# A change to a kernel

A Trainium2 kernel in Tile. Each change is traced through the code before it is run; then its result is given, and at the end why.

## The inputs

From the reference program:

~~~python
D_MODEL = 2048
BATCH = 1
SEQ = 256
DEPTH = 1
EPS = 1e-6
SSD_WIDTH = D_MODEL // 2
SSD_HEAD_DIM = 64
SSD_HEADS = SSD_WIDTH // SSD_HEAD_DIM
SSD_GROUPS = 2
SSD_STATE = 128
SSD_CONV = 4
SSD_CHUNK = 128
ATT_WIDTH = D_MODEL - SSD_WIDTH
ATT_HEAD_DIM = 128
ATT_HEADS = ATT_WIDTH // ATT_HEAD_DIM
ATT_KV_HEADS = 4
IDX_HEADS = 16
IDX_HEAD_DIM = 64
IDX_TOPK_MAX = 256
Q_BLOCK = 128
D_FF = 4 * D_MODEL
MIX_WIDTH = SSD_WIDTH + ATT_WIDTH
DT_COL_SCALE = 0.1
N_Z = SSD_WIDTH
N_BC = SSD_GROUPS * SSD_STATE
CONV_CH = SSD_WIDTH + 2 * N_BC
N_DT = SSD_HEADS
N_Q = ATT_HEADS * ATT_HEAD_DIM
N_KV = ATT_KV_HEADS * ATT_HEAD_DIM
N_QI = IDX_HEADS * IDX_HEAD_DIM
N_KI = IDX_HEAD_DIM
N_WI = IDX_HEADS
IN_SIZES = (N_Z, CONV_CH, N_DT, N_Q, N_KV, N_KV, N_QI, N_KI, N_WI)
IN_WIDTH = N_Z + CONV_CH + N_DT + N_Q + 2 * N_KV + N_QI + N_KI + N_WI
NSA_HEADS = 8
NSA_KV_GROUPS = 2
NSA_HPG = NSA_HEADS // NSA_KV_GROUPS
NSA_HEAD_DIM = 128
NSA_WIDTH = NSA_HEADS * NSA_HEAD_DIM
def setup_inputs(seed=0):
    out = dict(first_inputs(seed))
    for name, value in second_inputs(seed + 1).items():
        if name != "x":
            out[name + "_2"] = value
    return out
def setup_inputs(seed=0):
    import zlib
    import numpy as np
    out = dict(_drawn_inputs(seed))
    spreads = {}
    factors = {'conv_b': 6.872,
     'g_ssd': 4.369,
     'g_q': 8.0,
     'g_k': 8.0,
     'g_kidx': 4.367,
     'g_mlp': 3.142,
     'ln1_w_2': 8.0,
     'cmp_pe_k_2': 114.632,
     'cmp_pe_v_2': 145.752,
     'cmp_w1_k_2': 2.863,
     'cmp_w2_k_2': 3.009,
     'gdn_norm_w_2': 23.385,
     'ln2_w_2': 17.614,
     'ln_f_w_2': 21.956,
     'rel_table_2': 20.045}
    for name, (base, spread) in spreads.items():
        noise = np.random.default_rng([zlib.crc32(name.encode()), seed]).standard_normal(out[name].shape)
        drawn = base * np.exp(spread * noise) if base else spread * noise
        out[name] = jnp.asarray(drawn.astype(out[name].dtype))
    for name, factor in factors.items():
        out[name] = (out[name] * factor).astype(out[name].dtype)
    return out
~~~

## The kernel

This version passes the check below. Parts that the changes do not touch are left out, as marked.

~~~python
import math
from contextlib import ExitStack
import numpy as np
import concourse.bass as bass
import concourse.tile as tile
from concourse import mybir
F32 = mybir.dt.float32
F32R = mybir.dt.float32r
BF16 = mybir.dt.bfloat16
AF = mybir.ActivationFunctionType
OP = mybir.AluOpType
AX = mybir.AxisListType
BIG = 1e30
SENT = -3e38
EPS = 1e-6
def shape_constants():
    p = np.arange(128)[:, None]
    j = np.arange(128)[None, :]
    same = (p // 64) == (j // 64)
    parts = {
        "ident": p == j,
        "utri": p <= j,
# ... lines 23 to 42 left out
    cols, off, at = [], 0, {}
    for k, a in parts.items():
        a = a.astype(np.float32)
        at[k] = (off, a.shape[1])
# ... lines 47 to 49 left out
def build(ctx, tc, I, out, tap=None, upto=99):
    nc = tc.nc
    V, S, G, PE = nc.vector, nc.scalar, nc.gpsimd, nc.tensor
    tap = tap or (lambda *a: None)
    _, at = shape_constants()
    cst = ctx.enter_context(tc.tile_pool(name="cst", bufs=1))
    stp = ctx.enter_context(tc.tile_pool(name="stp", bufs=3))
    whp = ctx.enter_context(tc.tile_pool(name="whp", bufs=4))
    wlp = ctx.enter_context(tc.tile_pool(name="wlp", bufs=4))
    sb = ctx.enter_context(tc.tile_pool(name="sb", bufs=1))
    sm = ctx.enter_context(tc.tile_pool(name="sm", bufs=2))
    pp = ctx.enter_context(tc.tile_pool(name="pp", bufs=2, space=bass.MemoryType.PSUM))
    drp = ctx.enter_context(tc.tile_pool(name="drp", bufs=1, space=bass.MemoryType.DRAM))
    NP, N4, N2, N1 = 7, 17, 16, 5
    def sp(shape, dt=F32, name="sp"):
        return sb.tile(shape, dt, name=name, tag="sp", bufs=NP)
    def s4(shape, dt=F32, name="s4"):
        return sb.tile(shape, dt, name=name, tag="s4", bufs=N4)
    def s2(shape, dt=F32, name="s2"):
        return sb.tile(shape, dt, name=name, tag="s2", bufs=N2)
    def s1(shape, dt=F32, name="s1"):
        return sb.tile(shape, dt, name=name, tag="s1", bufs=N1)
    def tiny(shape, name, bufs=2):
        return sm.tile(shape, F32, name=name, bufs=bufs)
    def psum(kind, shape):
        return pp.tile(shape, F32, name=kind, bufs=2)
    def tok(a):
        return a.rearrange("(t p) d -> p t d", p=128)
    def x_panels():
        return [sp([128, 2, 512], name=f"X{p}") for p in range(4)]
    x_dram = tok(I["x"][0])
    def rows_in(name, parts, eng=nc.scalar):
        t = s2([128, 128], name=name)
        r = 0
        for ap, n in parts:
            eng.dma_start(t[r:r + n, :], ap)
            r += n
        return t
    def vec(name, n):
        a = I[name]
        a = a[0] if len(a.shape) == 2 else a
        return a.rearrange("(k p) -> k p", p=128), n
    def load_x(p):
        x = sp([128, 2, 512], name=f"X{p}")
        nc.sync.dma_start(x, x_dram[:, :, p * 512:(p + 1) * 512])
        return x
    X = [load_x(0)]
    g_in = rows_in("P0", [vec("g_mix", 16)], nc.sync)
    idt = cst.tile([128, 128], F32, name="idt")
    nc.scalar.dma_start(idt, I["consts"][:, :128])
    ident = idt
    C = cst.tile([128, at["hot"][0] - 128], F32, name="C")
    def const(name):
        o, n = at[name]
        return C[:, o - 128:o - 128 + n]
    utri = const("utri")
    ones = cst.tile([128, 128], F32, name="ones")
    V.memset(ones, 1.0)
    mhalf = cst.tile([128, 32], F32, name="mhalf")
    V.memset(mhalf, -0.5)
    warm = cst.tile([128, 1], F32, name="warm")
    S.activation(warm, mhalf[:, :1], AF.Exp)
    def rows(name, parts, r, t=None):
        t = rows_in(name, parts) if t is None else t
        ps = psum("tp", [128, 512])
        PE.transpose(ps[:, :r], t[:r, :], ident[:r, :r])
        o = cst.tile([128, r], F32, name=name + "T")
        V.tensor_copy(o, ps[:, :r])
        return o
    g_mix = rows("P0", None, 16, g_in)
    def b3(ap, n):
        return ap[:, :, None].to_broadcast([ap.shape[0], ap.shape[1], n])
    def mid(ap, n):
        return ap[:, None, :].to_broadcast([ap.shape[0], n, ap.shape[1]])
    def rstd(ss, inv, name, post=None):
        n = ss.shape[1]
        v = tiny([128, n], "rv" + str(n))
        V.tensor_scalar(v, ss, inv, EPS, op0=OP.mult, op1=OP.add)
        r = tiny([128, n], name)
        G.tensor_tensor(r, v, mhalf[:, :n], op=OP.pow)
        if post:
            V.tensor_scalar(r, r, post, None, op0=OP.mult)
        return r
    junk = cst.tile([128, 512], BF16, name="junk")
    def sumsq(dst, src):
        S.activation(junk[:, :src.shape[-1]], src, AF.Square, accum_out=dst)
    def split(ps, hi, lo, gain=None):
        S.activation(hi, ps, AF.Copy, scale=1.0 if gain is None else gain)
        if gain is None:
            V.tensor_tensor(lo, ps, hi.bitcast(F32), op=OP.subtract)
        else:
            V.scalar_tensor_tensor(lo, ps, gain, hi.bitcast(F32), op0=OP.mult, op1=OP.subtract)
    def quarter(name):
        return s4([128, 4, 256], F32R, name + "h"), s4([128, 4, 256], F32R, name + "l")
    def at_k(act):
        return lambda kt: tuple(a[:, kt % 4, :] for a in act[kt // 4])
    def panel(w, r0, KT, c0, n, lhs, order=None, before=None, tail=0):
        ps = [psum(f"mm{t}", [128, 512]) for t in range(2)]
        order = list(order if order is not None else range(KT))
        first, last = order[0], order[-1]
        kc = 4
        late = []
        def mms(t, kt, wa, wb):
            xh, xl = lhs(kt)
            sl = slice(t * 128, t * 128 + 128)
            PE.matmul(ps[t][:, :n], xh[:, sl], wa, start=kt == first, stop=False)
            PE.matmul(ps[t][:, :n], xh[:, sl], wb, start=False, stop=False)
            PE.matmul(ps[t][:, :n], xl[:, sl], wa, start=False, stop=kt == last)
        for i in range(0, len(order), kc):
# ... lines 159 to 161 left out
            s = stp.tile([128, 2048], F32, name="wst")
            nc.sync.dma_start(s[:, :kc * n].rearrange("p (k n) -> p k n", k=kc),
                              w[r0 + k0 * 128:r0 + (k0 + kc) * 128, c0:c0 + n].rearrange("(k p) n -> p k n", p=128))
            for h in range(2):
                a = whp.tile([128, 1024], F32R, name="whi")
                b = wlp.tile([128, 1024], F32R, name="wlo")
# ... lines 168 to 170 left out
                for kk in range(2):
# ... lines 172 to 174 left out
                    if i + 2 * h + kk < len(order) - tail:
                        mms(1, kt, wa, wb)
                    else:
                        late.append((1, kt, wa, wb))
        for m in late:
            mms(*m)
        return ps
    SPAIRS = (2, 4, 6)
    turn = [0]
    def two_forms():
        f = s4([128, 2, 512], name="ff")
        return f[:, 0].rearrange("p (k t c) -> p k t c", k=2, t=2), f[:, 1].rearrange("p (f c) -> p f c", f=4)
    def a_forms(f, forms, j):
        sf = f[1]
        f = f[0]
        V.tensor_tensor(sf[:, 0], f[:, 0, 1], f[:, 1, 1], op=OP.add)
        V.tensor_tensor(sf[:, 2], f[:, 0, 0], f[:, 0, 1], op=OP.subtract)
        V.tensor_tensor(sf[:, 1], sf[:, 0], f[:, 0, 0], op=OP.subtract)
        V.tensor_tensor(sf[:, 3], f[:, 1, 0], sf[:, 1], op=OP.subtract)
        sh, sl = s2([128, 4, 128], F32R, "sfh"), s2([128, 4, 128], F32R, "sfl")
        split(flat(sf), flat(sh), flat(sl))
        forms[j] = sh, sl
    def forms_of(act, pairs):
        forms = {}
        for j in pairs:
            f = two_forms()
            k0 = 2 * (j % 2)
            h, l = (flat(a[:, k0:k0 + 2]).bitcast(F32) for a in act[j // 2])
            V.tensor_tensor(f[0].rearrange("p k t c -> p (k t c)"), h, l, op=OP.add)
            a_forms(f, forms, j)
        return forms
    def wide(w, r0, c0, lhs, forms, order=range(8)):
        ka, kb = (("mm0", "mm1"), ("tp", "sx"))[::1 - 2 * (turn[0] % 2)]
        turn[0] += 1
        B = {}
        for k, names in zip((ka[0], ka[1], kb[0], kb[1]), (("P2", "P3"), ("P4", "E"), ("P1", "P5"), ("P6", "P7"))):
            for b in names:
                B[b] = psum(k, [128, 512])
        ns = len(forms)
        left = {b: 3 * ns + (0 if b in ("P1", "P5", "P6", "P7") else 6 * (8 - ns)) for b in B}
        left["E"] = 6 * (8 - ns)
        total = dict(left)
        def mm(b, x, y):
            PE.matmul(B[b], x, y, start=left[b] == total[b], stop=left[b] == 1)
            left[b] -= 1
        def product(b, xh, xl, wa, wb):
            mm(b, xh, wa)
            mm(b, xh, wb)
            mm(b, xl, wa)
        def parts(src, n=1024):
            a = whp.tile([128, 1024], F32R, name="whi")
            b = wlp.tile([128, 1024], F32R, name="wlo")
            S.activation(a[:, :n], src, AF.Copy)
            V.tensor_tensor(b[:, :n], src, a[:, :n].bitcast(F32), op=OP.subtract)
            return [(a[:, o:o + 512], b[:, o:o + 512]) for o in range(0, n, 512)]
        for j in order:
            s = stp.tile([128, 2048], F32, name="wst")
            nc.sync.dma_start(s.rearrange("p (k n) -> p k n", k=2),
                              w[r0 + j * 256:r0 + j * 256 + 256, c0:c0 + 1024].rearrange("(k p) n -> p k n", p=128))
            if j not in forms:
                for kk in range(2):
                    xh, xl = lhs(2 * j + kk)
                    wl = parts(s[:, kk * 1024:(kk + 1) * 1024])[::-1]
                    for i, l, b in ((0, 1, "P3"), (1, 1, "E"), (0, 0, "P2"), (1, 0, "P4")):
                        h = slice(i * 128, i * 128 + 128)
                        product(b, xh[:, h], xl[:, h], *wl[l])
                continue
            t13 = sp([128, 2, 512], name="t13")
            V.tensor_tensor(t13, s.rearrange("p (k l n) -> p k l n", k=2, l=2)[:, :, 0],
                            s[:, :1024].rearrange("p (l n) -> p l n", l=2)[:, ::-1], op=OP.subtract)
            t24 = sp([128, 2, 512], name="t24")
            V.tensor_tensor(t24[:, 0], s[:, 1024:1536], t13[:, 0], op=OP.subtract)
            V.tensor_tensor(t24[:, 1], s[:, 1536:], t24[:, 0], op=OP.subtract)
            (a1h, a1l), (a2h, a2l) = lhs(2 * j), lhs(2 * j + 1)
            m1, m2 = slice(0, 128), slice(128, 256)
            sh, sl = forms[j]
            def sums(n):
                return sh[:, n - 1], sl[:, n - 1]
            w11, w22 = parts(s[:, 512:1536])
            product("P1", a1h[:, m1], a1l[:, m1], *w11)
            product("P3", *sums(4), *w22)
            u1, u3 = parts(flat(t13))
            product("P5", *sums(1), *u1)
            product("P7", *sums(3), *u3)
            u2, u4 = parts(flat(t24))
            product("P6", *sums(2), *u2)
            product("P4", a2h[:, m2], a2l[:, m2], *u4)
            (w21,) = parts(s[:, 1536:], 512)
            product("P2", a2h[:, m1], a2l[:, m1], *w21)
        return B, ka
    def shared(B):
        p1, u2, u4, v = (s2([128, 512], name=n) for n in ("cp1", "cu2", "cu4", "cv"))
        S.activation(p1, B["P1"], AF.Copy)
        V.tensor_tensor(u2, B["P6"], p1, op=OP.add)
        V.tensor_tensor(u4, B["P5"], u2, op=OP.add)
        V.tensor_tensor(u2, B["P7"], u2, op=OP.add)
        V.tensor_tensor(v, B["P5"], u2, op=OP.add)
        return ((0, 1, u4, B["P3"]), (1, 1, v, B["E"]), (0, 0, p1, B["P2"]), (1, 0, u2, B["P4"]))
    def store_cols(ps, c0, n, r, segs):
        for lo, hi, dst in segs:
            a, b = max(lo, c0), min(hi, c0 + n)
            if a < b:
                for t in range(2):
                    S.activation(dst(t)[:, a - lo:b - lo], ps[t][:, a - c0:b - c0], AF.Copy, scale=r[:, t:t + 1])
    def both(tile_):
        return lambda t: tile_[:, t]
    def cols(start, total, parts):
        base = total // parts // 2 * 2
        sizes = [base] * parts
        left = total - base * parts
        i = 0
        while left > 0:
            step = min(2, left)
            sizes[i] += step
            left -= step
            i += 1
        o = []
        for z in sizes:
            o.append((start, z))
            start += z
        return o
    def x_to_act(x, q, gain, forms=None, p=0):
        for k0 in range(0, 4, 2):
            ps = psum("tp", [128, 512]).rearrange("p (k t c) -> p k t c", k=2, t=2)
            for kk in range(2):
                for t in range(2):
                    PE.transpose(ps[:, kk, t, :], x[:, t, (k0 + kk) * 128:(k0 + kk + 1) * 128], ident)
            if forms is not None and 2 * p + k0 // 2 in SPAIRS:
                f = two_forms()
                for kk in range(2):
                    S.activation(f[0][:, kk], ps[:, kk], AF.Copy, scale=gain[:, k0 + kk:k0 + kk + 1])
                f_to_act(f, q, k0, forms, 2 * p + k0 // 2)
                continue
            for kk in range(2):
                k = k0 + kk
                split(ps[:, kk].rearrange("p t c -> p (t c)"), q[0][:, k], q[1][:, k], gain[:, k:k + 1])
    def f_to_act(f, q, k0, forms, j):
        fv = f[0].rearrange("p k t c -> p (k t c)")
        split(fv, flat(q[0][:, k0:k0 + 2]), flat(q[1][:, k0:k0 + 2]))
        a_forms(f, forms, j)
    def x_rstd(ssx, name):
        ss = tiny([128, 2], "ssr")
        V.tensor_reduce(ss, ssx, axis=AX.X, op=OP.add)
        return rstd(ss, 1.0 / 2048, name)
    def flat(ap):
        return ap.rearrange("p k c -> p (k c)")
    def add_blocks(B, P):
        out_ = shared(B)
        for i, l, part, bank in out_:
            x = X[2 * P + 1 - l][:, i]
            V.tensor_tensor(x, part, x, op=OP.add)
        for i, l, part, bank in out_:
            x = X[2 * P + 1 - l][:, i]
            V.tensor_tensor(x, bank, x, op=OP.add)
    def ffn(act, forms, w_up, w_down, r, after, tail=0):
        for s_ in range(4):
            hT, hforms = [], {}
            for P in range(2):
                B, tags = wide(w_up, 0, s_ * 2048 + P * 1024, at_k(act), forms)
                us = {}
                for i, l, part, bank in shared(B):
                    V.tensor_tensor(part, bank, part, op=OP.add)
                    S.activation(part, part, AF.Relu, scale=r[:, i:i + 1])
                    S.activation(part, part, AF.Square)
                    us[i, l] = part
                for l in (1, 0):
                    q = quarter("hT")
                    p = len(hT)
                    hT.append(q)
                    for k0 in range(0, 4, 2):
                        pt = psum(tags[k0 // 2], [128, 512])
                        pv = pt.rearrange("p (k t c) -> p k t c", k=2, t=2)
                        for kk in range(2):
                            for t in range(2):
                                c = (k0 + kk) * 128
                                PE.transpose(pv[:, kk, t, :], us[t, l][:, c:c + 128], ident)
                        j = 2 * p + k0 // 2
                        if j in SPAIRS:
                            f = two_forms()
                            S.activation(f[0].rearrange("p k t c -> p (k t c)"), pt, AF.Copy)
                            f_to_act(f, q, k0, hforms, j)
                        else:
                            split(pt, flat(q[0][:, k0:k0 + 2]), flat(q[1][:, k0:k0 + 2]))
            for P in range(2):
                if (s_, P) == (3, 1):
                    for p in (2, 3):
                        ps = panel(w_down, s_ * 2048, 16, p * 512, 512, at_k(hT), tail=tail if p == 3 else 0)
                        for t in range(2):
                            V.tensor_tensor(X[p][:, t], ps[t], X[p][:, t], op=OP.add)
                            after(p, t)
                    continue
                B, _ = wide(w_down, s_ * 2048, P * 1024, at_k(hT), hforms)
                add_blocks(B, P)
                if s_ == 3:
                    for p in range(2):
                        for t in range(2):
                            after(p, t)
    ssx = tiny([128, 2, 4], "ssx", bufs=2)
    xn = []
    def next_x(p):
        if p > 0:
            X.append(load_x(p))
        q = quarter("xn")
        x_to_act(X[p], q, g_mix[:, 4 * p:4 * p + 4])
        xn.append(q)
        for t in range(2):
            sumsq(ssx[:, t, p:p + 1], X[p][:, t])
    w_in = I["w_in"][0]
    QI = [sp([128, 1024], name=f"QI{t}") for t in range(2)]
    KW = tiny([128, 2, 80], "KW", bufs=1)
    r = None
    for c0, n in cols(4624, 1104, 3):
        ps = panel(w_in, 0, 16, c0, n, at_k(xn), before=next_x if r is None else None)
# ... lines 388 to 391 left out
    P1 = rows("P1", [vec("g_mlp", 16), vec("ln1_w_2", 16), vec("ln2_w_2", 16),
                     vec("g_ssd", 8), vec("conv_b", 12), vec("g_q", 1), vec("g_k", 1),
                     vec("gdn_norm_w_2", 1), (I["cmp_pe_k_2"][0], 32)], 103)
    g_mlp, g_ln1, g_ln2 = (P1[:, 16 * i:16 * i + 16] for i in range(3))
# ... lines 396 to 399 left out
    P2 = rows("P2", [(I["conv_w"][0].rearrange("j (k p) -> (j k) p", p=128), 48),
                     (I["cmp_pe_v_2"][0], 32)], 80)
    conv_w, pe_v = P2[:, 0:48], P2[:, 48:80]
    P3 = rows("P3", [(I["conv_w_2"][0].rearrange("j (k p) -> (j k) p", p=128), 96)], 96)
    g_ki = cst.tile([128, 1], F32, name="g_ki")
# ... lines 405 to 407 left out
    V.tensor_scalar(conv_w, conv_w, 0.5, None, op0=OP.mult)
    V.tensor_scalar(conv_b, conv_b, 0.5, None, op0=OP.mult)
    V.tensor_scalar(P3, P3, 0.5, None, op0=OP.mult)
    V.tensor_scalar(g_q, g_q, 128 ** -0.5, None, op0=OP.mult)
    def bcast_row(name, n, cols):
        t = cst.tile([128, n], F32, name="b_" + name)
        a = I[name]
        nc.scalar.dma_start(t, bass.AP(tensor=a.tensor, offset=a.offset, ap=[[0, 128], [1, n]]))
        return t
# ... lines 417 to 428 left out
    KD = s1([128, 2, 128], name="KD")
# ... lines 430 to 432 left out
    ps = psum("tp", [128, 512])
# ... lines 434 to 441 left out
        ps = psum("tp", [128, 512])
# ... lines 443 to 479 left out
        V.tensor_tensor(sel, sel, cm, op=OP.add)
# ... lines 481 to 485 left out
    DT = tiny([128, 2, 16], "DT", bufs=1)
    for c0, n in cols(2560, 2064, 5):
        ps = panel(w_in, 0, 16, c0, n, at_k(xn))
# ... lines 489 to 491 left out
        def tmp(k):
            return tiny([128, n], f"{name}{k}", bufs=1)
        ax, e, d, s2_, p = tmp(0), tmp(1), tmp(2), tmp(3), tmp(4)
        V.scalar_tensor_tensor(ax, x, -1.0, x, op0=OP.mult, op1=OP.max)
        S.activation(e, ax, AF.Exp, scale=-1.0)
        V.tensor_scalar(d, e, 2.0, None, op0=OP.add)
        V.reciprocal(d, d)
        V.tensor_tensor(e, e, d, op=OP.mult)
        V.tensor_tensor(s2_, e, e, op=OP.mult)
# ... lines 501 to 503 left out
        V.scalar_tensor_tensor(p, p, 1.0, e, op0=OP.add, op1=OP.mult)
        V.tensor_scalar(ax, x, 0.0, None, op0=OP.max)
        V.scalar_tensor_tensor(dst, p, 2.0, ax, op0=OP.mult, op1=OP.add)
    dts = tiny([128, 2, 16], "dts", bufs=1)
    V.tensor_tensor(DT, DT, mid(dt_bias, 2), op=OP.add)
    softplus(dts.rearrange("p t h -> p (t h)"), DT.rearrange("p t h -> p (t h)"), 32, "sp1")
    adt = tiny([128, 2, 16], "adt", bufs=1)
    V.tensor_tensor(adt, dts, mid(neg_a, 2), op=OP.mult)
# ... lines 512 to 514 left out
    ps = psum("sx", [128, 512])
# ... lines 516 to 535 left out
    for src, dst, gain, nh in ((lambda t: K1[:, t], [kT], g_k, 4), (lambda t: Q1[t], qT, g_q, 8)):
        for j in range(0, nh, 2):
# ... lines 538 to 542 left out
            S.activation(flat(dst[j // 4][:, j % 4:j % 4 + 2]), ps, AF.Copy, scale=gain)
    def softmax_rows(P, ps, bias, nh, nk, guard=False, gate=None, scale=None):
        if scale is None:
            V.tensor_tensor(P, ps, bias, op=OP.add)
# ... lines 547 to 550 left out
        V.tensor_reduce(nm, P, axis=AX.X, op=OP.max, negate=True)
# ... lines 552 to 561 left out
        V.tensor_tensor(P, P, b3(su, nk), op=OP.mult)
    yatt = [quarter("yatt") for _ in range(2)]
    for g in range(4):
        Ps = []
        for t in range(2):
# ... lines 567 to 571 left out
            P = s2([128, 512], name=f"P{t}")[:, :2 * nk].rearrange("p (e c) -> p e c", e=2)
# ... lines 573 to 575 left out
        ps = psum("tp", [128, 512])
# ... lines 577 to 582 left out
        ps = psum("tp", [128, 512])
# ... lines 584 to 586 left out
        ps = psum("sx", [128, 512])
# ... lines 588 to 592 left out
        k0 = 2 * (g % 2)
# ... lines 594 to 617 left out
        V.scalar_tensor_tensor(acc, th, 1.0, acc, op0=OP.add, op1=OP.mult)
        return acc
    def to_tokens(src, t):
        ps = psum("tp", [128, 512])
        for c in range(4):
            PE.transpose(ps[:, c * 128:(c + 1) * 128], src[:, c, t * 128:(t + 1) * 128], ident)
        return ps
    def v8(ap):
        return ap.rearrange("p (h d) -> p h d", d=64)
    xsd, xdt = [], []
    BC = None
    for p in range(3):
        ps = panel(w_in, 0, 16, 1024 + 512 * p, 512, at_k(xn))
# ... lines 631 to 642 left out
        else:
            BC = xc
    Y = xsd
    ps = psum("tp", [128, 512])
# ... lines 647 to 650 left out
    for t in range(2):
        for g in range(2):
# ... lines 653 to 656 left out
            MT = []
            for q in range(2):
                ps = psum("sx", [128, 512])
                E = s2([128, 4, 128], name="E")
# ... lines 661 to 675 left out
            if t == 1:
# ... lines 677 to 680 left out
                ST = s2([128, 512], name="ST")
                S.activation(ST, ps, AF.Copy)
                ps = psum("sx", [128, 512])
                PE.matmul(ps, BC[:, 2 + g, 128:256], ST, start=True, stop=True)
                yo = s2([128, 512], name="yo")
                V.tensor_tensor(v8(yo), v8(ps), b3(ea[:, 8 * g:8 * g + 8], 64), op=OP.mult)
                V.tensor_tensor(Yg, Yg, yo, op=OP.add)
    def silu_cols(ps, t, n, rh, dst):
        S.activation(dst, ps[t][:, :n], AF.Tanh, scale=rh[:, t:t + 1])
        V.scalar_tensor_tensor(dst, dst, 1.0, ps[t][:, :n], op0=OP.add, op1=OP.mult)
    yssd = []
    rh = tiny([128, 2], "rh")
    V.tensor_scalar(rh, r, 0.5, None, op0=OP.mult)
    for g in range(2):
        ps = panel(w_in, 0, 16, 512 * g, 512, at_k(xn))
        ssg = tiny([128, 2], "ssg")
        z = sp([128, 2, 512], name="z")
# ... lines 698 to 706 left out
            V.tensor_scalar(Yg, Yg, rg[:, t:t + 1], None, op0=OP.mult)
        yssd.append(quarter("yssd"))
        x_to_act(Y[g], yssd[g], g_ssd[:, 4 * g:4 * g + 4])
    mix = yssd + yatt
    xn = []
    ssx = tiny([128, 2, 4], "ssx", bufs=2)
    def x_done(p, xn, gain, ssx, xforms):
        q = quarter("xn")
        x_to_act(X[p], q, gain[:, 4 * p:4 * p + 4], xforms, p)
        xn.append(q)
        for t in range(2):
            sumsq(ssx[:, t, p:p + 1], X[p][:, t])
    X = x_panels()
    xforms = {}
    for p in range(4):
        nc.scalar.dma_start(X[p], x_dram[:, :, p * 512:(p + 1) * 512])
    for p in range(2):
        ps = panel(I["w_out"][0], 0, 16, p * 512, 512, at_k(mix), order=list(range(8, 16)) + list(range(8)))
        for t in range(2):
            V.tensor_tensor(X[p][:, t], ps[t], X[p][:, t], op=OP.add)
        x_done(p, xn, g_mlp, ssx, xforms)
    add_blocks(wide(I["w_out"][0], 0, 1024, at_k(mix), forms_of(mix, (6, 0, 2)), (4, 5, 6, 7, 0, 1, 2, 3))[0], 1)
    for p in (2, 3):
        x_done(p, xn, g_mlp, ssx, xforms)
    r = x_rstd(ssx, "r2")
    x2 = []
    ssx2 = tiny([128, 2, 4], "ssx", bufs=2)
    xsave = drp.tile([128, 4, 2, 512], F32, name="xsave")
    def after1(p, t):
        sumsq(ssx2[:, t, p:p + 1], X[p][:, t])
        if t == 1:
            q = quarter("x2")
            x_to_act(X[p], q, g_ln1[:, 4 * p:4 * p + 4])
            x2.append(q)
            nc.scalar.dma_start(xsave[:, p], X[p])
    ffn(xn, xforms, I["w_up"][0], I["w_down"][0], r, after1)
    if upto == 2:
        for p in range(4):
            nc.sync.dma_start(tok(out[0])[:, :, p * 512:(p + 1) * 512], X[p])
        return
    xn = x2
    r = x_rstd(ssx2, "r3")
    rh = tiny([128, 2], "rh")
    V.tensor_scalar(rh, r, 0.5, None, op0=OP.mult)
    w_in2 = I["w_in_2"][0]
    Z2 = [sp([128, 1024], name=f"Z2{t}") for t in range(2)]
    AB = tiny([128, 2, 16], "AB", bufs=1)
    zcols = cols(5656, 1040, 3)
    def z_panel(c0, n):
        ps = panel(w_in2, 0, 16, c0, n, at_k(xn))
        nz = min(n, 6680 - c0)
        for t in range(2):
            silu_cols(ps, t, nz, rh, Z2[t][:, c0 - 5656:c0 - 5656 + nz])
        store_cols(ps, c0, n, r, [(6680, 6696, both(AB))])
    z_panel(*zcols[2])
    gl = tiny([128, 2, 8], "gl", bufs=1)
# ... lines 763 to 765 left out
    V.tensor_tensor(gl, gl, mid(neg_a2, 2), op=OP.mult)
    beta = tiny([128, 2, 8], "beta", bufs=1)
    S.activation(beta, AB[:, :, 8:16], AF.Tanh, scale=0.5)
    V.tensor_scalar(beta, beta, 0.5, 0.5, op0=OP.mult, op1=OP.add)
# ... lines 770 to 775 left out
        ps = psum("sx", [128, 512])
# ... lines 777 to 787 left out
    lv = const("lv")
    def hd(ap):
        return ap.rearrange("p (h d) -> p h d", d=128)
    def to_heads(src):
        ps = psum("tp", [128, 512])
        for i in range(4):
            PE.transpose(ps[:, i * 128:(i + 1) * 128], src[:, i], ident)
        return ps
    ob = []
    Os = [None] * 4
    GD = [None, None]
    St = [None, None]
    def gdn_in(gi):
        qkv = [None] * 3
        kr, rks, rqs = [], [], []
        for part in (1, 0, 2):
            c0 = 2584 + part * 1024 + gi * 512
            ps = panel(w_in2, 0, 16, c0, 512, at_k(xn))
            if gi == 0 and part == 1:
                decays()
            ch = part * 8 + gi * 4
            qkv[part] = conv_group(ps, r, lambda j, c: P3[:, j * 24 + ch + c:j * 24 + ch + c + 1], None)
            if part == 2:
                continue
            for t in range(2):
                pt = to_tokens(qkv[part], t)
                sq = s2([128, 4, 128], name="gsq")
                S.activation(flat(sq), pt, AF.Square)
                ss = tiny([128, 4], "sg")
                V.tensor_reduce(ss, sq, axis=AX.X, op=OP.add)
                if part == 1:
                    kr.append(s2([128, 4, 128], name="kr"))
                    S.activation(flat(kr[t]), pt, AF.Copy)
                    rks.append(rstd(ss, 1.0, f"rk{t}"))
                else:
                    rqs.append(rstd(ss, 1.0, f"rq{t}", 128 ** -0.5))
        GD[gi] = qkv, kr, rks, rqs
    def gdn_unit(gi, t):
# ... lines 826 to 828 left out
        rk_, rq_ = rks[t], rqs[t]
        kb = kr[t]
# ... lines 831 to 835 left out
        V.tensor_tensor(kd, kb, b3(re_, 128), op=OP.mult)
        V.tensor_tensor(kb, kb, b3(rb, 128), op=OP.mult)
# ... lines 838 to 841 left out
        ps = psum("sx", [128, 512])
        D = s2([128, 4, 128], name="D")
# ... lines 844 to 849 left out
        qgT = s2([128, 4, 128], name="qgT")
# ... lines 851 to 855 left out
        A = s2([128, 4, 128], name="A")
        W = s2([128, 4, 128], name="W")
# ... lines 858 to 867 left out
        V.tensor_tensor(Tt, mid(ident, 4), Tt, op=OP.subtract)
        T = s2([128, 4, 128], name="T")
        S.activation(flat(T), to_heads(Tt), AF.Copy)
        for l in range(1, 6):
            b = 1 << l
            m = 128 // (2 * b)
            N = s2([128, 4, 128], name="N")
            V.tensor_tensor(N, A, mid(lv[:, l * 128:(l + 1) * 128], 4), op=OP.mult)
            P = s2([128, 4, 128], name="Pl")
            G.memset(P, 0.0)
            def half(ap, o):
                return ap.rearrange("p (m o b) -> p m o b", o=2, b=b)[:, :, o]
            def halves(ap, o):
                return ap.rearrange("p h (m o b) -> p (h m) o b", o=2, b=b)[:, :, o]
            def packed(ps):
                return ps[:, :256].rearrange("p (hm b) -> p hm b", b=b)
# ... lines 884 to 887 left out
            S.activation(halves(P, 0), packed(ps), AF.Copy)
            ps = psum("sx", [128, 512])
            for i in range(4):
                PE.matmul(ps[:, i * 64:(i + 1) * 64].rearrange("p (m b) -> p m b", b=b), P[:, i], half(Tt[:, i], 1),
                          start=True, stop=True)
            V.tensor_tensor(halves(Tt, 1), halves(Tt, 1), packed(ps), op=OP.subtract)
            if l < 5:
                T = s2([128, 4, 128], name="T")
                S.activation(flat(T), to_heads(Tt), AF.Copy)
        u = vb
        ps = psum("sx", [128, 512])
        for i in range(4):
            PE.matmul(ps[:, i * 128:(i + 1) * 128], Tt[:, i], vb[:, i], start=True, stop=True)
        S.activation(flat(u), ps, AF.Copy)
        wT = kbg
        ps = psum("sx", [128, 512])
        for i in range(4):
            PE.matmul(ps[:, i * 128:(i + 1) * 128], kbg[:, i], Tt[:, i], start=True, stop=True)
        S.activation(flat(wT), ps, AF.Copy)
        O = s2([128, 4, 128], name="O")
        for e in range(2):
            R = slice(64 * e, 64 * e + 64)
            n = 2 * t + e
            if n > 0:
                ps = psum("sx", [128, 512])
                for i in range(4):
                    PE.matmul(ps[R, i * 128:(i + 1) * 128], wT[:, i, R], St[gi][:, i], start=True, stop=True)
                V.tensor_tensor(flat(u[R]), flat(u[R]), ps[R], op=OP.subtract)
            ps = psum("sx", [128, 512])
            for i in range(4):
                if n > 0:
                    PE.matmul(ps[R, i * 128:(i + 1) * 128], qgT[:, i, R], St[gi][:, i], start=True, stop=False)
                PE.matmul(ps[R, i * 128:(i + 1) * 128], W[R, i, R], u[R, i], start=n == 0, stop=True)
            if n < 3:
                ps2 = psum("sx", [128, 512])
                for i in range(4):
                    PE.matmul(ps2[:, i * 128:(i + 1) * 128], kd[R, i], u[R, i], start=True, stop=True)
                Sn = s2([128, 4, 128], name="St")
                if n == 0:
                    V.tensor_copy(flat(Sn), ps2)
                else:
                    for i in range(4):
                        V.scalar_tensor_tensor(Sn[:, i], St[gi][:, i], eG[:, n, 4 * gi + i:4 * gi + i + 1],
                                               ps2[:, i * 128:(i + 1) * 128], op0=OP.mult, op1=OP.add)
                St[gi] = Sn
            V.tensor_tensor(O[R], hd(ps[R]), b3(rq_[R], 128), op=OP.mult)
        Os[2 * gi + t] = O
    gdn_in(0)
    gdn_unit(0, 0)
    gdn_in(1)
    gdn_unit(0, 1)
    gdn_unit(1, 0)
    gdn_unit(1, 1)
    for c0, n in zcols[:2]:
        z_panel(c0, n)
    ho, hn = at["hot"]
    no, nn = at["neg"]
# ... lines 945 to 949 left out
    nc.scalar.dma_start(rel, I["rel_table_2"])
    ps = psum("sx", [128, 512])
    PE.matmul(ps[:8, :384], rel, hot[:32], start=True, stop=True)
    fr = s2([128, 384], name="fr")
    V.tensor_tensor(fr[:8], ps[:8, :384], neg[:8], op=OP.add)
    frd = drp.tile([8, 384], F32, name="frd")
# ... lines 956 to 962 left out
    NQ = [sp([128, 1024], name=f"NQ{t}") for t in range(2)]
# ... lines 964 to 966 left out
    GA = tiny([128, 2, 24], "GA", bufs=1)
    def nsa_panel(c0, n, before=None):
        ps = panel(w_in2, 0, 16, c0, n, at_k(xn), before=before)
        store_cols(ps, c0, n, r, [(0, 1024, lambda t: NQ[t]), (1024, 1536, both(KVc)), (1536, 2048, both(KVs)),
                                  (2048, 2560, both(KVw)), (2560, 2584, both(GA))])
# ... lines 972 to 974 left out
    def head_T(dst, src, j0, scale=1.0):
        ps = psum("tp", [128, 512])
        pv = ps.rearrange("p (k t c) -> p k t c", k=2, t=2)
        for kk in range(2):
            for t in range(2):
                PE.transpose(pv[:, kk, t], src(t)[:, (j0 + kk) * 128:(j0 + kk + 1) * 128], ident)
        S.activation(flat(dst), ps, AF.Copy, scale=scale)
# ... lines 982 to 998 left out
    def mlp_up(u, w1):
        ps = psum("mm0", [128, 512])
        def part(i):
            s_ = stp.tile([128, 2048], F32, name="wst")
            nc.sync.dma_start(s_.rearrange("p (k n) -> p k n", k=8),
                              w1[i * 1024:(i + 1) * 1024].rearrange("(k p) n -> p k n", p=128))
            for h in range(2):
                a = whp.tile([128, 1024], F32R, name="whi")
                b = wlp.tile([128, 1024], F32R, name="wlo")
# ... lines 1008 to 1019 left out
        ps = psum("sx", [128, 512])
# ... lines 1021 to 1024 left out
        V.tensor_tensor(y, x, x, op=OP.mult)
        V.tensor_scalar(y, y, 0.044715, 1.0, op0=OP.mult, op1=OP.add)
        V.tensor_tensor(y, y, x, op=OP.mult)
        S.activation(y, y, AF.Tanh, scale=math.sqrt(2 / math.pi))
        V.scalar_tensor_tensor(y, y, 1.0, x, op0=OP.add, op1=OP.mult)
        ps = psum("tp", [128, 512])
# ... lines 1031 to 1035 left out
    def mlp_w2(w2):
        w2s = s1([128, 2, 128], name="w2s")
        nc.scalar.dma_start(w2s, w2.rearrange("(k p) n -> p k n", p=128))
        return w2s
    def mlp_prep():
        fs = []
        for j0, pe in ((0, pe_k), (2, pe_v)):
            cT = s2([128, 2, 256], name="cT")
            head_T(cT, lambda t: KVc[:, t], j0)
            fs.append(mlp_in(cT, pe))
        return fs
# ... lines 1047 to 1055 left out
    def up_next(c):
        next(ups)()
    nsa_panel(*nsa_cols[3])
    S.activation(GA, GA, AF.Tanh, scale=0.5)
    V.tensor_scalar(GA, GA, 0.5, 0.5, op0=OP.mult, op1=OP.add)
    nsa_panel(*nsa_cols[4], before=up_next)
    nsa_panel(*nsa_cols[5], before=up_next)
    for gi in range(2):
        obq = quarter("ob")
        ob.append(obq)
        for t in range(2):
            O = Os[2 * gi + t]
# ... lines 1068 to 1079 left out
    ps = psum("sx", [128, 512])
# ... lines 1081 to 1085 left out
    ps = psum("sx", [128, 512])
# ... lines 1087 to 1103 left out
    for t in range(2):
        nv = 7 + 8 * t
        off = 159 if t == 0 else 31
        P = tiny([128, 8, 15], f"Pc{t}", bufs=1)
        V.memset(P, 0.0)
        ps = psum("sx", [128, 512])
# ... lines 1110 to 1118 left out
        V.tensor_reduce(nm, Pv, axis=AX.X, op=OP.max, negate=True)
        V.tensor_scalar(nm, nm, 1e20, None, op0=OP.min)
        V.tensor_tensor(Pv, Pv, b3(nm, nv), op=OP.add)
        S.activation(Pv, Pv, AF.Exp)
        su = tiny([128, 8], "suc")
        V.tensor_reduce(su, Pv, axis=AX.X, op=OP.add)
# ... lines 1125 to 1127 left out
        V.tensor_tensor(Pv, Pv, b3(su, nv), op=OP.mult)
        Pc.append(P)
    oa = []
    for g in range(2):
        oq = quarter("oa")
        oa.append(oq)
        for e2 in range(0, 4, 2):
            PT = []
            for br, (kT_, KV) in enumerate(((ksT, KVs), (kwT, KVw))):
                Ps = []
                for t in range(2):
# ... lines 1139 to 1143 left out
                    P = s2([128, 512], name=f"NP{t}")[:, :2 * nk].rearrange("p (e c) -> p e c", e=2)
# ... lines 1145 to 1178 left out
    M = []
    for p in range(4):
        ps = panel(w_in2, 0, 16, 8744 + p * 512, 512, at_k(xn))
# ... lines 1182 to 1184 left out
        ps = panel(I["w_pb_2"][0], 0, 8, p * 512, 512, at_k(ob))
# ... lines 1186 to 1189 left out
    forms = forms_of(xn, SPAIRS)
    for P in range(2):
        B, _ = wide(w_in2, 0, 6696 + P * 1024, at_k(xn), forms)
# ... lines 1193 to 1197 left out
        for p in (2 * P, 2 * P + 1):
            ps = panel(I["w_pa_2"][0], 0, 8, p * 512, 512, at_k(oa))
            for t in range(2):
                th = ths[p, t]
                V.scalar_tensor_tensor(th, th, 1.0, ps[t], op0=OP.add, op1=OP.mult)
                V.tensor_tensor(M[p][:, t], M[p][:, t], th, op=OP.add)
            q = quarter("mT")
            for k0 in range(0, 4, 2):
                pt = psum("tp", [128, 512])
                pv = pt.rearrange("p (k t c) -> p k t c", k=2, t=2)
                for kk in range(2):
                    for t in range(2):
                        PE.transpose(pv[:, kk, t], M[p][:, t, (k0 + kk) * 128:(k0 + kk + 1) * 128], ident)
                split(pt, flat(q[0][:, k0:k0 + 2]), flat(q[1][:, k0:k0 + 2]), 0.5)
            M[p] = q
    X = x_panels()
    for p in range(4):
        nc.scalar.dma_start(X[p], xsave[:, p])
    xn = []
    xforms = {}
    ssx = tiny([128, 2, 4], "ssx", bufs=2)
    forms = forms_of(M, SPAIRS)
    for P in range(2):
        add_blocks(wide(I["w_o_2"][0], 0, P * 1024, at_k(M), forms)[0], P)
        for p in (2 * P, 2 * P + 1):
            x_done(p, xn, g_ln2, ssx, xforms)
    r = x_rstd(ssx, "r4")
    tap("x3", X[0])
    ssf = tiny([128, 2, 4], "ssx", bufs=2)
    lnf = I["ln_f_w_2"]
    g_f = []
    def after2(p, t):
        if t == 0:
            g_f.append(s2([128, 512], name="lnf"))
# ... lines 1232 to 1242 left out
        S.activation(X[0][:, t], X[0][:, t], AF.Copy, scale=rf)
        nc.sync.dma_start(o[:, :512], X[0][:, t])
        V.tensor_scalar(X[1][:, t], X[1][:, t], rf, None, op0=OP.mult)
        nc.sync.dma_start(o[:, 512:1024], X[1][:, t])
        S.activation(X[2][:, t], X[2][:, t], AF.Copy, scale=rf)
        nc.sync.dma_start(o[:, 1024:1536], X[2][:, t])
    ffn(xn, xforms, I["w_up_2"][0], I["w_down_2"][0], r, after2, tail=8)
_INS = ["x", "g_mix", "w_in", "conv_w", "conv_b", "dt_bias", "a_log", "d_skip", "g_ssd", "g_q", "g_k", "g_kidx",
        "w_out", "g_mlp", "w_up", "w_down", "rel_table_2", "ln1_w_2", "w_in_2", "cmp_pe_k_2", "cmp_pe_v_2",
        "cmp_w1_k_2", "cmp_w2_k_2", "cmp_w1_v_2", "cmp_w2_v_2", "conv_w_2", "a_log_2", "dt_bias_2",
        "gdn_norm_w_2", "w_pa_2", "w_pb_2", "w_o_2", "ln2_w_2", "w_up_2", "w_down_2", "ln_f_w_2"]
def kernel(**inputs):
    import concourse.bacc as bacc
    from concourse.bass_utils import run_bass_kernel_spmd
    nc = bacc.Bacc("TRN2", target_bir_lowering=False, num_devices=1)
    arrays, aps = {}, {}
    for name in _INS + ["consts"]:
        a = shape_constants()[0] if name == "consts" else np.ascontiguousarray(inputs[name])
        arrays[f"in_{name}_dram"] = a
        aps[name] = nc.dram_tensor(f"in_{name}_dram", a.shape, mybir.dt.from_np(a.dtype), kind="ExternalInput").ap()
    out = nc.dram_tensor("out_0_dram", (1, 256, 2048), F32, kind="ExternalOutput").ap()
# ... lines 1264 to 1268 left out
~~~

## The check

Each version is built for the chip and then run in the instruction-level simulator with its race detector on. The run must end, and the outputs must be finite and agree with the reference within bounds. A version can fail by a data race, a semaphore race, a deadlock, NaN or inf, wrong values, a read of memory that it has not written, or a refusal by the build. The simulator fills memory that was never written with NaN and refuses most reads of bytes that still belong to an earlier tile. Tile gives a tile its slot at its first write; tiles of one tag take their slots in the order in which the code first writes them, while other ready work may be reordered; a deadlock over slots is found when the kernel is built.

## Change 1, to the kernel above

~~~diff
--- before.py
+++ after.py
@@ -203,15 +203,18 @@
             V.tensor_tensor(f[0].rearrange("p k t c -> p (k t c)"), h, l, op=OP.add)
             a_forms(f, forms, j)
         return forms
-    def wide(w, r0, c0, lhs, forms, order=range(8)):
+    def wide(w, r0, c0, lhs, forms, order=range(8), spairs=None, hooks={}):
         ka, kb = (("mm0", "mm1"), ("tp", "sx"))[::1 - 2 * (turn[0] % 2)]
         turn[0] += 1
         B = {}
-        for k, names in zip((ka[0], ka[1], kb[0], kb[1]), (("P2", "P3"), ("P4", "E"), ("P1", "P5"), ("P6", "P7"))):
-            for b in names:
-                B[b] = psum(k, [128, 512])
-        ns = len(forms)
-        left = {b: 3 * ns + (0 if b in ("P1", "P5", "P6", "P7") else 6 * (8 - ns)) for b in B}
+        def banks(tags, *names):
+            for k, pair_ in zip(tags, names):
+                for b in pair_:
+                    B[b] = psum(k, [128, 512])
+        banks(ka, ("P2", "P3"), ("P4", "E"))
+        spairs = tuple(forms) if spairs is None else spairs
+        ns = len(spairs)
+        left = {b: 3 * ns + (0 if b in ("P1", "P5", "P6", "P7") else 6 * (8 - ns)) for b in ("P1", "P2", "P3", "P4", "P5", "P6", "P7", "E")}
         left["E"] = 6 * (8 - ns)
         total = dict(left)
         def mm(b, x, y):
@@ -228,17 +231,21 @@
             V.tensor_tensor(b[:, :n], src, a[:, :n].bitcast(F32), op=OP.subtract)
             return [(a[:, o:o + 512], b[:, o:o + 512]) for o in range(0, n, 512)]
         for j in order:
+            if j in hooks:
+                hooks[j](kb)
             s = stp.tile([128, 2048], F32, name="wst")
             nc.sync.dma_start(s.rearrange("p (k n) -> p k n", k=2),
                               w[r0 + j * 256:r0 + j * 256 + 256, c0:c0 + 1024].rearrange("(k p) n -> p k n", p=128))
-            if j not in forms:
+            if j not in spairs:
                 for kk in range(2):
                     xh, xl = lhs(2 * j + kk)
                     wl = parts(s[:, kk * 1024:(kk + 1) * 1024])[::-1]
-                    for i, l, b in ((0, 1, "P3"), (1, 1, "E"), (0, 0, "P2"), (1, 0, "P4")):
+                    for i, l, b in ((0, 0, "P2"), (0, 1, "P3"), (1, 0, "P4"), (1, 1, "E")):
                         h = slice(i * 128, i * 128 + 128)
                         product(b, xh[:, h], xl[:, h], *wl[l])
                 continue
+            if "P1" not in B:
+                banks(kb, ("P1", "P5"), ("P6", "P7"))
             t13 = sp([128, 2, 512], name="t13")
             V.tensor_tensor(t13, s.rearrange("p (k l n) -> p k l n", k=2, l=2)[:, :, 0],
                             s[:, :1024].rearrange("p (l n) -> p l n", l=2)[:, ::-1], op=OP.subtract)
@@ -269,7 +276,7 @@
         V.tensor_tensor(u4, B["P5"], u2, op=OP.add)
         V.tensor_tensor(u2, B["P7"], u2, op=OP.add)
         V.tensor_tensor(v, B["P5"], u2, op=OP.add)
-        return ((0, 1, u4, B["P3"]), (1, 1, v, B["E"]), (0, 0, p1, B["P2"]), (1, 0, u2, B["P4"]))
+        return ((0, 0, p1, B["P2"]), (0, 1, u4, B["P3"]), (1, 0, u2, B["P4"]), (1, 1, v, B["E"]))
     def store_cols(ps, c0, n, r, segs):
         for lo, hi, dst in segs:
             a, b = max(lo, c0), min(hi, c0 + n)
@@ -293,9 +300,9 @@
             o.append((start, z))
             start += z
         return o
-    def x_to_act(x, q, gain, forms=None, p=0):
+    def x_to_act(x, q, gain, forms=None, p=0, tags=("tp", "tp")):
         for k0 in range(0, 4, 2):
-            ps = psum("tp", [128, 512]).rearrange("p (k t c) -> p k t c", k=2, t=2)
+            ps = psum(tags[k0 // 2], [128, 512]).rearrange("p (k t c) -> p k t c", k=2, t=2)
             for kk in range(2):
                 for t in range(2):
                     PE.transpose(ps[:, kk, t, :], x[:, t, (k0 + kk) * 128:(k0 + kk + 1) * 128], ident)
@@ -326,11 +333,16 @@
         for i, l, part, bank in out_:
             x = X[2 * P + 1 - l][:, i]
             V.tensor_tensor(x, bank, x, op=OP.add)
-    def ffn(act, forms, w_up, w_down, r, after, tail=0):
+    def ffn(act, forms, w_up, w_down, late, after, tail=0):
+        r = None
+        def hook(tags):
+            nonlocal r
+            r = late(tags)
         for s_ in range(4):
             hT, hforms = [], {}
             for P in range(2):
-                B, tags = wide(w_up, 0, s_ * 2048 + P * 1024, at_k(act), forms)
+                B, tags = wide(w_up, 0, s_ * 2048 + P * 1024, at_k(act), forms, spairs=SPAIRS,
+                               hooks={2: hook} if r is None else {})
                 us = {}
                 for i, l, part, bank in shared(B):
                     V.tensor_tensor(part, bank, part, op=OP.add)
@@ -710,9 +722,9 @@
     mix = yssd + yatt
     xn = []
     ssx = tiny([128, 2, 4], "ssx", bufs=2)
-    def x_done(p, xn, gain, ssx, xforms):
+    def x_done(p, xn, gain, ssx, xforms, tags=("tp", "tp")):
         q = quarter("xn")
-        x_to_act(X[p], q, gain[:, 4 * p:4 * p + 4], xforms, p)
+        x_to_act(X[p], q, gain[:, 4 * p:4 * p + 4], xforms, p, tags)
         xn.append(q)
         for t in range(2):
             sumsq(ssx[:, t, p:p + 1], X[p][:, t])
@@ -726,9 +738,10 @@
             V.tensor_tensor(X[p][:, t], ps[t], X[p][:, t], op=OP.add)
         x_done(p, xn, g_mlp, ssx, xforms)
     add_blocks(wide(I["w_out"][0], 0, 1024, at_k(mix), forms_of(mix, (6, 0, 2)), (4, 5, 6, 7, 0, 1, 2, 3))[0], 1)
-    for p in (2, 3):
-        x_done(p, xn, g_mlp, ssx, xforms)
-    r = x_rstd(ssx, "r2")
+    def late1(tags):
+        for p in (2, 3):
+            x_done(p, xn, g_mlp, ssx, xforms, tags)
+        return x_rstd(ssx, "r2")
     x2 = []
     ssx2 = tiny([128, 2, 4], "ssx", bufs=2)
     xsave = drp.tile([128, 4, 2, 512], F32, name="xsave")
@@ -739,7 +752,7 @@
             x_to_act(X[p], q, g_ln1[:, 4 * p:4 * p + 4])
             x2.append(q)
             nc.scalar.dma_start(xsave[:, p], X[p])
-    ffn(xn, xforms, I["w_up"][0], I["w_down"][0], r, after1)
+    ffn(xn, xforms, I["w_up"][0], I["w_down"][0], late1, after1)
     if upto == 2:
         for p in range(4):
             nc.sync.dma_start(tok(out[0])[:, :, p * 512:(p + 1) * 512], X[p])
@@ -913,11 +926,14 @@
                 for i in range(4):
                     PE.matmul(ps[R, i * 128:(i + 1) * 128], wT[:, i, R], St[gi][:, i], start=True, stop=True)
                 V.tensor_tensor(flat(u[R]), flat(u[R]), ps[R], op=OP.subtract)
+            if n > 0:
+                ps = psum("sx", [128, 512])
+                for i in range(4):
+                    PE.matmul(ps[R, i * 128:(i + 1) * 128], qgT[:, i, R], St[gi][:, i], start=True, stop=True)
+                S.activation(flat(O[R]), ps[R], AF.Copy)
             ps = psum("sx", [128, 512])
             for i in range(4):
-                if n > 0:
-                    PE.matmul(ps[R, i * 128:(i + 1) * 128], qgT[:, i, R], St[gi][:, i], start=True, stop=False)
-                PE.matmul(ps[R, i * 128:(i + 1) * 128], W[R, i, R], u[R, i], start=n == 0, stop=True)
+                PE.matmul(ps[R, i * 128:(i + 1) * 128], W[R, i, R], u[R, i], start=True, stop=True)
             if n < 3:
                 ps2 = psum("sx", [128, 512])
                 for i in range(4):
@@ -930,7 +946,9 @@
                         V.scalar_tensor_tensor(Sn[:, i], St[gi][:, i], eG[:, n, 4 * gi + i:4 * gi + i + 1],
                                                ps2[:, i * 128:(i + 1) * 128], op0=OP.mult, op1=OP.add)
                 St[gi] = Sn
-            V.tensor_tensor(O[R], hd(ps[R]), b3(rq_[R], 128), op=OP.mult)
+            if n > 0:
+                V.tensor_tensor(flat(O[R]), ps[R], flat(O[R]), op=OP.add)
+            V.tensor_tensor(O[R], O[R] if n > 0 else hd(ps[R]), b3(rq_[R], 128), op=OP.mult)
         Os[2 * gi + t] = O
     gdn_in(0)
     gdn_unit(0, 0)
@@ -1217,11 +1235,16 @@
     xforms = {}
     ssx = tiny([128, 2, 4], "ssx", bufs=2)
     forms = forms_of(M, SPAIRS)
-    for P in range(2):
-        add_blocks(wide(I["w_o_2"][0], 0, P * 1024, at_k(M), forms)[0], P)
-        for p in (2 * P, 2 * P + 1):
-            x_done(p, xn, g_ln2, ssx, xforms)
-    r = x_rstd(ssx, "r4")
+    add_blocks(wide(I["w_o_2"][0], 0, 0, at_k(M), forms)[0], 0)
+    wo = I["w_o_2"][0]
+    def first_half(tags):
+        for p in range(2):
+            x_done(p, xn, g_ln2, ssx, xforms, tags)
+    add_blocks(wide(wo, 0, 1024, at_k(M), forms, hooks={2: first_half})[0], 1)
+    def late2(tags):
+        for p in (2, 3):
+            x_done(p, xn, g_ln2, ssx, xforms, tags)
+        return x_rstd(ssx, "r4")
     tap("x3", X[0])
     ssf = tiny([128, 2, 4], "ssx", bufs=2)
     lnf = I["ln_f_w_2"]
@@ -1246,7 +1269,7 @@
         nc.sync.dma_start(o[:, 512:1024], X[1][:, t])
         S.activation(X[2][:, t], X[2][:, t], AF.Copy, scale=rf)
         nc.sync.dma_start(o[:, 1024:1536], X[2][:, t])
-    ffn(xn, xforms, I["w_up_2"][0], I["w_down_2"][0], r, after2, tail=8)
+    ffn(xn, xforms, I["w_up_2"][0], I["w_down_2"][0], late2, after2, tail=8)
 _INS = ["x", "g_mix", "w_in", "conv_w", "conv_b", "dt_bias", "a_log", "d_skip", "g_ssd", "g_q", "g_k", "g_kidx",
         "w_out", "g_mlp", "w_up", "w_down", "rel_table_2", "ln1_w_2", "w_in_2", "cmp_pe_k_2", "cmp_pe_v_2",
         "cmp_w1_k_2", "cmp_w2_k_2", "cmp_w1_v_2", "cmp_w2_v_2", "conv_w_2", "a_log_2", "dt_bias_2",
~~~

### Trace

1. Hunks in order.
 - `wide` signature, banks, counters: ka tiles are created first, kb tiles (P1, P5, P6, P7) are deferred; `ns` comes from `spairs`.
 - `wide` loop: `hooks[j](kb)` runs before the load of pair j, the plain product order becomes P2, P3, P4, E, and kb is made at the first Strassen pair.
 - `shared`: order of the returned tuple.
 - `x_to_act` and `x_done`: a `tags` argument chooses the PSUM tag.
 - `ffn`: takes `late`, and computes `r` inside a hook at j=2.
 - `late1`: x_done(2), x_done(3) and r2 move into the first up-projection.
 - `gdn_unit`: the state product gets its own "sx" tile, copied to `O`, then added.
 - `first_half`, `late2`: the same postponement around `w_o_2`.

2. Do the matmul counts still match? In the first up-projection `SPAIRS` gives ns=3 although `xforms` then holds only key 2. P2, P3 and P4 start at 9+30=39, E at 30, and P1, P5, P6, P7 at 9. Five plain pairs give each of P2, P3, P4, E 2·3=6 matmuls, so 30 each. Three Strassen pairs add 3 each to P2, P3, P4 and to the four product banks. The totals are met, so `left[b] == 1` falls on the last matmul. Taking `len(forms)` would have been wrong here; `spairs=SPAIRS` closes it. In the other calls `tuple(forms)` has three keys.

3. Is every operand made before it is read? Up-projection, order 0..7: j=0 reads k tiles 0 to 3, which are xn[0]; j=1 also xn[0] (kt 2, 3). At j=2 the hook runs first, appending xn[2], xn[3] and forms 4 and 6. Then j=2 reads xn[1] and `forms[2]`, made by x_done(1), where 2·1+0=2 is in SPAIRS. j=4 and j=6 read forms filled by the hook, and j=5, 7 read xn[2] and xn[3]. `at_k(act)` indexes the same list object that `x_done` appends to, since `xn = x2` comes only after `ffn`. Nothing is missing.

4. Is `r` there for every reader? `hook` declares `nonlocal r` within `ffn`, and `r = late(tags)` runs inside the first `wide`. The Relu with `scale=r[:, i:i+1]` follows that call. At s_=0, P=1, `r is None` is false, so the hook does not run twice. `ssx` columns 0, 1 come from earlier x_done calls and 2, 3 from the hook, before `x_rstd(ssx, "r2")`. The order in the code is complete.

5. PSUM slots with the deferred banks. The first wide (`turn` 0) has ka=(mm0, mm1), kb=(tp, sx). The next has ka=(tp, sx), kb=(mm0, mm1). j=0 of the second writes P2, P3 in tp and P4, E in sx; those slots were P1, P5, P6, P7 of the first, released by `shared`. The hook transposes into mm0 and mm1: two tiles each over p=2, 3, in slots of the first wide's P2, P3, P4, E, released by the bank additions in `add_blocks`. Those additions also produce the X being transposed. Do they depend on anything later? No: they need only the first wide's matmuls. Then P1, P5 take mm0 after the x_to_act tiles are read by ScalarE and VectorE; all those reads precede in code. Four ka tiles held throughout occupy other tags, so no cycle.

6. Does the first wide with order (4,5,6,7,0,1,2,3) have its banks? j=4 is plain and writes P2, P3, P4, E; j=6 makes kb. All eight exist before `shared`, and every later wide contains a member of SPAIRS.

7. SBUF in tag s4 (17 slots). At `late1` the mix quarters, 8 slots, have their last matmul in the preceding wide. xn holds 4, then 8, plus an `ff`. During `first_half` M holds 8, xn grows to 4, plus one or two `ff`: 14 at most. The later hT peak is 8+8+1=17, as formerly, since the hook's `ff` tiles are read before hT begins. In s2 the w_o forms hold 6, the first wide's `shared` tiles 4, the xforms 2: 12 of 16. The sp tag holds four X, then t13 and t24, in 7.

8. Reordered `shared` and plain products: each tuple keeps its (i, l, part, bank) identity; (0,0) with p1 and P2, (1,0) with u2 and P4, as before. The plain loop pairs b with the same (i, l). `u2` is read in `u4` and overwritten as P7+u2 before `v`, which is unchanged. The eviction order changes only timing. The following `pt` tiles on `tags` need ka banks freed by additions earlier in code.

9. X hazards for `first_half`: x_done(0), (1) read X[0], X[1], written by `add_blocks(..., 0)`, emitted before the second wide. The second add_blocks, P=1, writes X[3] and X[2] only (2·1+1-l). `late2` reads those inside `ffn`; `ffn` first modifies X in the s_=0 down-projection, after the hook. The residual order stands.

10. GDN arithmetic. For n>0: ps = qgT·St, `S.activation(flat(O[R]), ps[R], AF.Copy)`; a new ps = W·u; O = ps + O; O = O·rq. This equals the old (qgT·St + W·u)·rq. For n=0 the branch reads `hd(ps[R])` directly and `O[R]` is written without being read. For n=1 R is 64..127, and the copy covers all 4·128 columns, so no unwritten row is read. `ps2` is separate, so `ps` survives until the final add.

11. GDN operand rules. The add has one PSUM input (`ps[R]`) and one SBUF input; the Trainium skill allows VectorE one tensor input from PSUM. The copy is a 4-byte ScalarE read of PSUM into SBUF. The in-place O multiply has two SBUF inputs, O[R] and rq_[R], both starting at partition 64·e, the same quadrant. Each matmul is a whole group with `start=True, stop=True`; the skill's PSUM page says first_mm clears bits, not data, so column i+1 does not harm column i.

12. GDN slots. In "sx", the w product, state product, W product and ps2 alternate over 2 slots: the third needs the first, freed by the u subtraction; ps2 needs the second, freed by the copy into O. Neither waits on later work. In s2, O is now first written before Sn when t=1, so O, Sn and the old St coexist. Visible live tiles in unit (0,1): two kr, Os[0], St, u, wT, kd, qgT, W, O, Sn, which is 11 of 16. In (1,1): three Os, St, five operands, O, Sn, again 11. Some of gdn_unit is left out and is not guessed at; A, N, Pl, T and Tt have finished by then, so this is below the unit's earlier pressure.

13. Weighing. No counter, operand, slot order or arithmetic was found broken. The riskiest new access is the read of `forms[4]`, `forms[6]` and xn[2], xn[3] within the same wide that produces them; `if j in hooks: hooks[j](kb)` before j=2 closes it, with `spairs=SPAIRS` for the counts. The second is the slot use of O, closed by the count in step 12. The forecast is a pass.

Verdict before the run: it passes the check (chance of passing: 89 in 100).

### Result

The version passed the check. It also gave the right result on a Trainium2 chip.

## Why change 1 passed

A near version deadlocked:

~~~text
DeadlockException: Deadlock detected!
Tile tp_3749 (needed by I-3750, InstMatmult from kernel.py::304) is waiting for a slot of tag 'tp' (without tag= or offset=, a tile's tag is its name) of pool 'pp' (bufs=2); all of that tag's slots are held by tp_3671, tp_3672.
Tile whi_3939 (needed by I-3941, InstActivation from kernel.py::228) is waiting for a slot of tag 'whi' (without tag= or offset=, a tile's tag is its name) of pool 'whp' (bufs=4); all of that tag's slots are held by whi_3900, whi_3910, whi_3920, whi_3930.
[cut]
~~~

From that version to this one (the hunks that bear on the fault; 2 others are left out):

~~~diff
--- before.py
+++ after.py
@@ -231,5 +233,5 @@
         for j in order:
             if j in hooks:
-                hooks[j]()
+                hooks[j](kb)
             s = stp.tile([128, 2048], F32, name="wst")
             nc.sync.dma_start(s.rearrange("p (k n) -> p k n", k=2),
@@ -297,7 +301,7 @@
             start += z
         return o
-    def x_to_act(x, q, gain, forms=None, p=0):
+    def x_to_act(x, q, gain, forms=None, p=0, tags=("tp", "tp")):
         for k0 in range(0, 4, 2):
-            ps = psum("tp", [128, 512]).rearrange("p (k t c) -> p k t c", k=2, t=2)
+            ps = psum(tags[k0 // 2], [128, 512]).rearrange("p (k t c) -> p k t c", k=2, t=2)
             for kk in range(2):
                 for t in range(2):
@@ -332,7 +336,7 @@
     def ffn(act, forms, w_up, w_down, late, after, tail=0):
         r = None
-        def hook():
+        def hook(tags):
             nonlocal r
-            r = late()
+            r = late(tags)
         for s_ in range(4):
             hT, hforms = [], {}
@@ -719,7 +723,7 @@
     xn = []
     ssx = tiny([128, 2, 4], "ssx", bufs=2)
-    def x_done(p, xn, gain, ssx, xforms):
+    def x_done(p, xn, gain, ssx, xforms, tags=("tp", "tp")):
         q = quarter("xn")
-        x_to_act(X[p], q, gain[:, 4 * p:4 * p + 4], xforms, p)
+        x_to_act(X[p], q, gain[:, 4 * p:4 * p + 4], xforms, p, tags)
         xn.append(q)
         for t in range(2):
@@ -735,7 +739,7 @@
         x_done(p, xn, g_mlp, ssx, xforms)
     add_blocks(wide(I["w_out"][0], 0, 1024, at_k(mix), forms_of(mix, (6, 0, 2)), (4, 5, 6, 7, 0, 1, 2, 3))[0], 1)
-    def late1():
+    def late1(tags):
         for p in (2, 3):
-            x_done(p, xn, g_mlp, ssx, xforms)
+            x_done(p, xn, g_mlp, ssx, xforms, tags)
         return x_rstd(ssx, "r2")
     x2 = []
@@ -1234,11 +1238,11 @@
     add_blocks(wide(I["w_o_2"][0], 0, 0, at_k(M), forms)[0], 0)
     wo = I["w_o_2"][0]
-    def first_half():
+    def first_half(tags):
         for p in range(2):
-            x_done(p, xn, g_ln2, ssx, xforms)
+            x_done(p, xn, g_ln2, ssx, xforms, tags)
     add_blocks(wide(wo, 0, 1024, at_k(M), forms, hooks={2: first_half})[0], 1)
-    def late2():
+    def late2(tags):
         for p in (2, 3):
-            x_done(p, xn, g_ln2, ssx, xforms)
+            x_done(p, xn, g_ln2, ssx, xforms, tags)
         return x_rstd(ssx, "r4")
     tap("x3", X[0])
~~~

The fragile place is the hook that `wide` runs at j=2 of the first up-projection. By then j=0 and j=1 have opened `P2`, `P3`, `P4` and `E`, and their groups end only with the last pairs, which need what the hook makes: xn[2], xn[3] and forms 4 and 6.

In the first up-projection `turn` is 1, so ka is ("tp", "sx") and `P2`, `P3` fill both "tp" slots. The near version called `hooks[j]()`, and `x_to_act` always took `psum("tp", [128, 512])`. Its transposes waited for accumulators that were waiting for them. The message shows this: a matmult needs tp_3749 while tp_3671 and tp_3672 hold "tp"; likely those are `P3` and `P2` in some order. The waiting "whi" tile is likely a consequence, since the message is cut.

This version calls `hooks[j](kb)`, and `psum(tags[k0 // 2], [128, 512])` takes mm0 and mm1. The preceding wide's accumulators there are released by `add_blocks` with no need of the hook.

The rule comes from the code (bufs=2, code-order first writes) and the message: work that an open accumulation waits for must not need a slot the open group holds. `first_half` runs at turn 19, with the same ka; `late2` at turn 20 has kb ("tp", "sx").

The trace in hindsight. Step 5 decided it: it set ka to (tp, sx), sent the hook to mm0 and mm1, and found "Four ka tiles held throughout occupy other tags, so no cycle". That is the very cycle the near version's message shows. One detail of step 3 is false: j=0 reads k tiles 0 and 1 (`lhs(2 * j + kk)`), not 0 to 3. Its conclusion stands, since j=0 and j=1 together read k tiles 0 to 3, all in xn[0]. Recounted: 39 and 30 matmuls, 9 for each product bank, and 11 visible s2 tiles in each of the two GDN units it counted. Step 5 worked only turns 0 and 1; turns 19 and 20 follow by the same line. Step 12 leaned partly on left-out lines of `gdn_unit`, where it called the rest "below the unit's earlier pressure". The pass settles that doubt for the build, and the chip result settles the GDN arithmetic.

To carry over. When work is moved inside an open PSUM accumulation, list the tags that the open groups hold at that trip, for each parity of an alternating choice. Check that the moved work takes its slots from tags whose holders can finish without it.
